# A change to a kernel

A Trainium2 kernel in Tile. Each change is traced through the code before it is run; then its result is given, and at the end why.

## The inputs

From the reference program:

~~~python
D_MODEL = 1024
BATCH = 1
SEQ = 1024
DEPTH = 1
D_CONV = D_MODEL // 2
CONV_WIDTH = 3
D_SSM = D_MODEL // 2
SSM_GROUP_DIM = 16
SSM_GROUPS = D_SSM // SSM_GROUP_DIM
SSM_STATE = 64
SSM_DT_MIN = 1e-3
SSM_DT_MAX = 1e-1
MLA_HEADS = 8
QK_NOPE = 64
QK_ROPE = 32
V_HEAD = 64
Q_LORA = D_MODEL // 4
KV_LORA = D_MODEL // 8
D_ATTN = MLA_HEADS * V_HEAD
ROPE_THETA = 10000.0
Q_BLOCK = 128
N_BRANCHES = 3
IN_MIX = 3 * D_CONV + D_SSM + Q_LORA + KV_LORA + QK_ROPE
N_IN = IN_MIX + N_BRANCHES * D_MODEL
IN_SPLITS = (
    D_CONV,
    2 * D_CONV,
    3 * D_CONV,
    3 * D_CONV + D_SSM,
    3 * D_CONV + D_SSM + Q_LORA,
    3 * D_CONV + D_SSM + Q_LORA + KV_LORA,
    IN_MIX,
    IN_MIX + D_MODEL,
    IN_MIX + 2 * D_MODEL,
)
N_EXPERTS = 32
N_EXPERT_GROUPS = 8
EXPERTS_PER_GROUP = N_EXPERTS // N_EXPERT_GROUPS
TOPK_GROUPS = 1
TOP_K = 2
D_EXPERT = D_MODEL // 4
EXPERT_BLOCK = 128
DEEPNORM_ALPHA = (2 * DEPTH) ** 0.25
DEEPNORM_BETA = (8 * DEPTH) ** -0.25
~~~

The reference program's inputs, by name, type and shape:

~~~text
x: float32 [1, 1024, 1024]
c: float32 [1, 1024]
positions: int32 [1, 1024]
w_ada: float32 [1, 1024, 6144]
b_ada: float32 [1, 6144]
w_in: float32 [1, 1024, 5536]
conv_w: float32 [1, 3, 512]
ssm_a_re: float32 [1, 32, 64]
ssm_a_im: float32 [1, 32, 64]
ssm_b_re: float32 [1, 32, 64, 16]
ssm_b_im: float32 [1, 32, 64, 16]
ssm_c_re: float32 [1, 32, 16, 64]
ssm_c_im: float32 [1, 32, 16, 64]
ssm_d: float32 [1, 512]
ssm_log_dt: float32 [1, 32]
ssm_w_glu: float32 [1, 512, 1024]
q_norm: float32 [1, 256]
w_uq: float32 [1, 256, 768]
kv_norm: float32 [1, 128]
w_uk: float32 [1, 128, 512]
w_uv: float32 [1, 128, 512]
w_up_conv: float32 [1, 512, 1024]
w_up_ssm: float32 [1, 512, 1024]
w_up_attn: float32 [1, 512, 1024]
w_o: float32 [1, 1024, 1024]
ln_g: float32 [1, 2, 1024]
ln_b: float32 [1, 2, 1024]
router_w: float32 [1024, 32]
router_bias: float32 [32]
exp_w1: float32 [1, 32, 1024, 256]
exp_w3: float32 [1, 32, 1024, 256]
exp_w2: float32 [1, 32, 256, 1024]
shared_w1: float32 [1, 1024, 256]
shared_w3: float32 [1, 1024, 256]
shared_w2: float32 [1, 256, 1024]
~~~

## The kernel

This version passes the check below. Parts that the changes do not touch are left out, as marked.

~~~python
import math
from contextlib import ExitStack
import numpy as np
import concourse.bass as bass
import concourse.tile as tile
from concourse import mybir
from concourse.masks import make_identity
F32 = mybir.dt.float32
F32R = mybir.dt.float32r
BF = mybir.dt.bfloat16
I32 = mybir.dt.int32
AF = mybir.ActivationFunctionType
ALU = mybir.AluOpType
AX = mybir.AxisListType
PSUM = bass.MemoryType.PSUM
DRAM = bass.MemoryType.DRAM
D = 1024
S = 1024
NT = S // 128
KT = D // 128
H = 8
DK = 96
E = 32
BLK = 128
MAXB = 2 * S // BLK + E - 1
# ... lines 26 to 31 stand in the diff
RMS_EPS = 1e-6
NEG = -1e30
MAGIC = 1.5 * 2.0 ** 23
def _parts(x, bits):
    out = []
    for _ in range(3):
        e = 2.0 ** (math.floor(math.log2(abs(x))) - bits + 1)
        out.append(math.floor(x / e) * e)
        x -= out[-1]
    return (*out, x)
PIO2 = _parts(math.pi / 2, 8)
INV_FREQ = np.float32(10000.0) ** (-np.arange(0, 32, 2, dtype=np.float32) / np.float32(32))
T_U, T_CQ, T_CKV, T_KR, T_CONV = 0, 4, 6, 7, 8
T_GC, T_GS, T_GA = 20, 28, 36
def bc(ap, axis, n):
    v = ap.unsqueeze(axis)
    shape = list(v.shape)
    shape[axis] = n
    return v.to_broadcast(shape)
class K:
# ... lines 52 to 57 left out
    def ps(self, tag):
        return self.psum.tile([128, 512], F32, name="ps_" + tag, tag=tag, bufs=self.banks[tag])
    def banks_for(self, **banks):
# ... lines 61 to 63 left out
        self.pst_ = self.ctx.enter_context(ExitStack())
        self.psum = self.pst_.enter_context(self.tc.tile_pool(name="psum", bufs=1, space=PSUM, reuse_waits="tile"))
        self.banks = banks
    def load(self, src, n=1024, pool=None):
        t = (pool or self.rawp).tile([128, 1024], F32, name="raw", tag="raw")
        self.nc.sync.dma_start(out=t[:, :n], in_=src)
        return t
    def split_into(self, hi, lo, src, hi_eng="act", lo_eng="dve"):
        nc = self.nc
        if hi_eng == "act":
            nc.scalar.copy(out=hi, in_=src)
        else:
            nc.vector.tensor_copy(out=hi, in_=src)
        e = nc.vector if lo_eng == "dve" else nc.gpsimd
        e.tensor_tensor(out=lo, in0=src, in1=hi.bitcast(F32), op=ALU.subtract)
    def split(self, src, n=1024, **kw):
        hi = self.whip.tile([128, 1024], F32R, name="whi", tag="whi")
        lo = self.whip.tile([128, 1024], F32R, name="wlo", tag="wlo")
        self.split_into(hi[:, :n], lo[:, :n], src[:, :n], **kw)
        return hi, lo
    def mm3(self, ps, wh, wl, xh, xl, first, last):
        mm = self.nc.tensor.matmul
        mm(ps, wl, xh, start=first, stop=False)
        mm(ps, wh, xl, start=False, stop=False)
        mm(ps, wh, xh, start=False, stop=last)
# ... lines 89 to 97 left out
    def proj(self, t, evac):
        raw = self.load(self.a["w_in"][t].rearrange("p k m -> p (k m)"))
        wh, wl = self.split(raw)
        for n in range(2):
            ps = self.ps("mm")
            for k in range(KT):
                self.mm3(ps, wh[:, k * 128:(k + 1) * 128], wl[:, k * 128:(k + 1) * 128],
                         self.hh[k][:, n * 512:(n + 1) * 512], self.hl[k][:, n * 512:(n + 1) * 512],
                         k == 0, k == KT - 1)
            evac(n, ps)
    def build(self):
        with ExitStack() as ctx:
# ... lines 110 to 112 left out
            pool = lambda st, name, **kw: st.enter_context(tc.tile_pool(name=name, bufs=1, reuse_waits="tile", **kw))
            self.dram = ctx.enter_context(tc.tile_pool(name="dram", bufs=1, space=DRAM))
# ... lines 115 to 119 left out
            self.sga, self.mgd = dt("sga", [KT, 128, S]), dt("mgd", [KT, 128, S])
            self.adad = dt("adad", [4, D])
            self.x1d, self.h2d, self.yd = dt("x1d", [S, D]), dt("h2d", [S, D]), dt("yd", [2 * S, D])
            stream, ear, ost, est, wst = (ctx.enter_context(ExitStack()) for _ in range(5))
# ... lines 124 to 148 left out
            for k in range(KT):
                raw = self.load(self.a["w_o"][k])
                self.nc.gpsimd.tensor_tensor(out=raw[:], in0=raw[:], in1=g1[:], op=ALU.mult)
                self.wo.append(self.pair(k))
                self.split_into(self.wo[k][:, 0], self.wo[k][:, 1], raw[:])
# ... lines 154 to 159 left out
            with ExitStack() as st:
                self.banks_for(tr=2, th=1, h=2, y=3)
# ... lines 162 to 166 left out
    def part(self, z, c):
        return self.mgp.tile([128, KT, 256], F32R, name=f"m{z}{c}", tag=f"m{z}{c}")
    def pair(self, n, dt=F32R):
        if isinstance(n, str):
            return self.mgp.tile([128, 2, D], dt, name="q" + n, tag="m" + n)
        return self.wop.tile([128, 2, D], dt, name=f"wo{n}", tag=f"wo{n}")
    def bslot(self, i, dt=F32):
        return self.basep.tile([128, D], dt, name=f"b{i}", tag=f"b{i}")
    def open_stream(self, st, side, raws, parts):
        self.rawp = st.enter_context(self.tc.tile_pool(name="rawp", bufs=raws, side=side, reuse_waits="tile"))
        self.whip = st.enter_context(self.tc.tile_pool(name="whip", bufs=parts, side=side, reuse_waits="tile"))
# ... lines 178 to 185 left out
    def ada_load(self, c, k, pool=None):
        src = self.a["w_ada"][k * 128:(k + 1) * 128, c * D:(c + 1) * D]
        if pool is None:
            return self.load(src)
        w = pool.tile([128, D], F32, name="wada", tag="wada", bufs=6)
        self.nc.sync.dma_start(out=w[:], in_=src)
# ... lines 192 to 199 left out
    def ada_col(self, out, acc, c, rows=128):
        ps = self.ps("mm")
        for j in range(8):
            self.nc.tensor.matmul(ps[:, j:j + 1], acc[:, j * 128:(j + 1) * 128], self.ones[0:rows, 0:1], start=True, stop=True)
        self.nc.vector.tensor_tensor(out=out, in0=ps[:, 0:8], in1=self.bcol[:, c * 8:c * 8 + 8], op=ALU.add)
    def mixer(self):
        tc, nc = self.tc, self.nc
        with ExitStack() as hs:
            hpool = hs.enter_context(tc.tile_pool(name="hpool", bufs=1, reuse_waits="tile"))
            self.hslot = lambda n, k, dt=F32R: hpool.tile([128, S], dt, name=f"{n}{k}", tag=f"{n[:2]}{k}")
            with ExitStack() as st:
                self.sgp = st.enter_context(tc.tile_pool(name="sgp", bufs=1, reuse_waits="tile"))
                self.s5p = st.enter_context(tc.tile_pool(name="s5p", bufs=1, reuse_waits="tile"))
                self.banks_for(mm=4, ss=4)
                with ExitStack() as s2:
                    self.s5t = s2.enter_context(tc.tile_pool(name="s5t", bufs=1, side="right", reuse_waits="tile"))
                    self.adap = s2.enter_context(tc.tile_pool(name="adap", bufs=1, reuse_waits="tile"))
# ... lines 217 to 222 left out
                with tc.tile_pool(name="s5q", bufs=1, reuse_waits="tile") as self.s5q:
                    prep = [self.s5_prep(q) for q in range(2)]
                    self.proj_u()
                    for q in range(4):
                        self.s5_run(q, prep[q])
                        if q < 2:
                            prep.append(self.s5_prep(q + 2))
# ... lines 230 to 232 left out
                with tc.tile_pool(name="qkv", bufs=1, reuse_waits="tile") as self.qkv:
                    self.proj_qkv()
                    self.gates_att(6, KT)
            with ExitStack() as st:
                self.brp = st.enter_context(tc.tile_pool(name="brp", bufs=1, reuse_waits="tile"))
                self.zst = st.enter_context(ExitStack())
                self.zp = self.zst.enter_context(tc.tile_pool(name="zp", bufs=1, side="right", reuse_waits="tile"))
                self.banks_for(mm=4, up=4)
# ... lines 241 to 255 left out
    def front(self):
        tc, nc, a, P = self.tc, self.nc, self.a, self.adap
        v, act = nc.vector, nc.scalar
        cT = P.tile([128, KT], F32, name="cT")
        act.dma_start(out=cT[:], in_=a["c"])
        xs = [self.hslot("hhx", i, F32) for i in range(NT)]
        for i in range(NT):
# ... lines 263 to 265 left out
        self.cond = self.cst.tile([128, KT], F32, name="cond")
        act.activation(out=self.cond[:], in_=cT[:], func=AF.Sigmoid)
        v.tensor_tensor(out=self.cond[:], in0=self.cond[:], in1=cT[:], op=ALU.mult)
        ht = [self.hslot("hlt", k, F32) for k in range(KT)]
        st = P.tile([128, 5, NT], F32, name="lnst")
        for h in range(2):
            hs = slice(4 * h, 4 * h + 4)
# ... lines 273 to 277 left out
            self.rsqrt(st[:, 2, hs], st[:, 1, hs], st[:, 3, hs], LN_EPS)
            v.scalar_tensor_tensor(out=st[:, 4, hs], in0=st[:, 0, hs], scalar=-1.0, in1=st[:, 2, hs], op0=ALU.mult, op1=ALU.mult)
            for i in range(4 * h, 4 * h + 4):
                act.activation(out=xs[i][:], in_=xs[i][:], func=AF.Identity, scale=st[:, 2, i:i + 1], bias=st[:, 4, i:i + 1])
            for k in range(KT):
# ... lines 283 to 287 left out
        pr = [self.ps("mm") for _ in range(2)]
        row, acc = P.tile([1, D], F32, name="arow"), P.tile([128, D], F32, name="acc")
        for k in range(KT):
            w = self.ada_load(0, k, P)
            for n in range(2):
                nc.tensor.matmul(pr[n][0:1, :], self.cond[:, k:k + 1], w[:, n * 512:(n + 1) * 512], start=k == 0, stop=k == KT - 1)
# ... lines 294 to 301 left out
        for k in range(KT):
            t = P.tile([128, S], F32, name="ht", tag="ht", bufs=2)
            act.activation(out=t[:], in_=ht[k][:], func=AF.Identity, scale=col[:, 8 + k:9 + k], bias=col[:, k:k + 1])
            self.hh.append(self.hslot("hh", k))
            self.hl.append(self.hslot("hl", k))
            self.split_into(self.hh[k][:], self.hl[k][:], t[:], hi_eng="dve")
# ... lines 308 to 327 left out
    def sincos(self, sin, cos, x, pool, shape, e):
# ... lines 329 to 334 left out
        src = x
        for part in PIO2:
            e.tensor_scalar(out=p[:], in0=k[:], scalar1=-part, scalar2=None, op0=ALU.mult)
            e.tensor_tensor(out=r[:], in0=src, in1=p[:], op=ALU.add)
            src = r[:]
# ... lines 340 to 376 left out
    def s5_params(self):
        nc, a, P = self.nc, self.a, self.s5p
# ... lines 379 to 389 left out
        nc.scalar.dma_start(out=pos[:], in_=bass.AP(a["positions"].tensor, 0, [[0, 16], [128, 8], [1, 128]]))
# ... lines 391 to 408 left out
        for dst, src in ((csd[0, 0:16], cs[:, 16:]), (csd[0, 16:32], cs[:, 16:]), (csd[1, 0:16], nsn[:]),
                         (csd[1, 16:32], sn[:, 16:])):
            nc.scalar.dma_start(out=dst.rearrange("f (b t) -> (f b) t", b=8), in_=src)
# ... lines 412 to 429 left out
        for i in range(9):
            src, dst = max(0, i - 3), max(0, i - 2)
            s0, s1, d0, d1 = z[:, src, 0], z[:, src, 1], z[:, dst, 0], z[:, dst, 1]
# ... lines 433 to 459 left out
        for g in range(2):
            sl = slice(64 * g, 64 * g + 64)
# ... lines 462 to 467 left out
        nc.gpsimd.affine_select(out=self.dmask[96:128, :], in_=self.dmask[96:128, :], pattern=[[-1, 16]],
                                compare_op=ALU.is_equal, fill=0.0, base=-16, channel_multiplier=1)
# ... lines 470 to 480 left out
    def proj_qkv(self):
# ... lines 482 to 493 left out
        for n in range(2):
            sl = slice(n * 512, (n + 1) * 512)
# ... lines 496 to 508 left out
        def evac(n, ps):
            sl = slice(n * 512, (n + 1) * 512)
# ... lines 511 to 518 left out
    def s5_prep(self, q):
# ... lines 520 to 522 left out
        pr = slice(4 * q, 4 * q + 4)
# ... lines 524 to 571 left out
    def s5_run(self, q, mats):
# ... lines 573 to 607 left out
        py = [self.ps("ss"), self.ps("ss")]
        for g in range(4):
# ... lines 610 to 613 left out
            for z in range(2):
                for h in range(2):
                    sl = slice(64 * h, 64 * h + 64)
# ... lines 617 to 627 left out
    def up(self, src, m, hi, lo, evac):
        if m % 2 == 0:
            raw = self.load(src[m // 2].rearrange("p m k f -> p (m k f)"))
            self.upw = self.split(raw)
        wh, wl = (w[:, (m % 2) * 512:(m % 2 + 1) * 512] for w in self.upw)
        for n in range(2):
            ps = self.ps("up")
            sl = slice(n * 512, (n + 1) * 512)
            for k in range(4):
                ks = slice(k * 128, (k + 1) * 128)
                self.mm3(ps[:], wh[:, ks], wl[:, ks], hi[:, k, sl], lo[:, k, sl], k == 0, k == 3)
            evac(n, ps)
    def gate(self, t, pool=None):
        sg = (pool or self.brp).tile([128, S], F32, name="sg", tag="sg", bufs=2)
        def evac(n, ps):
            self.nc.scalar.activation(out=sg[:, n * 512:(n + 1) * 512], in_=ps[:], func=AF.Sigmoid)
        self.proj(t, evac)
        return sg
    def branches(self):
        nc, P = self.nc, self.brp
        v = nc.vector
        mg = [P.tile([128, S], F32, name=f"mg{m}") for m in range(KT)]
# ... lines 650 to 653 left out
        for t in range(4):
# ... lines 655 to 659 left out
            def evac_c(n, ps, gx=gx):
                sl = slice(2 + n * 512, 2 + (n + 1) * 512)
                v.tensor_tensor(out=gx[:, sl], in0=ps[:], in1=gx[:, sl], op=ALU.mult)
            def evac_b(n, ps, gx=gx, cv=cv, t=t):
                sl = slice(n * 512, (n + 1) * 512)
# ... lines 665 to 670 left out
                self.split_into(ah[:, t, sl], al[:, t, sl], cv[:, sl])
# ... lines 672 to 674 left out
        for m in range(KT):
            sg = self.gate(T_GC + m)
            def evac(n, ps, m=m, sg=sg):
                sl = slice(n * 512, (n + 1) * 512)
# ... lines 679 to 681 left out
        for t in range(4):
# ... lines 683 to 686 left out
            self.split_into(gh[:, t], gl[:, t], g[:], hi_eng="dve")
        z = self.zp.tile([128, 4, S], F32, name="z")
        for t in range(4):
            pv = []
            self.up(self.a["w_glu"], 2 * t, gh, gl, lambda n, ps: pv.append(ps))
            def evac(n, ps, t=t, pv=pv):
                sl = slice(n * 512, (n + 1) * 512)
                nc.scalar.activation(out=z[:, t, sl], in_=ps[:], func=AF.Sigmoid)
# ... lines 695 to 697 left out
        for t in range(4):
            self.split_into(zh[:, t], zl[:, t], z[:, t])
        self.zst.close()
        self.early()
        for m in range(KT):
            sg = self.gate(T_GS + m)
            def evac(n, ps, m=m, sg=sg):
                sl = slice(n * 512, (n + 1) * 512)
# ... lines 706 to 709 left out
    def early(self):
        P = self.ear.enter_context(self.tc.tile_pool(name="earp", bufs=1, side="right", reuse_waits="tile"))
        two = lambda n: [P.tile([128, S], F32R, name=n + z) for z in "hl"]
        self.ukv, self.ckv = two("ukv"), two("ckv")
        for (hi, lo), src in ((self.ukv, self.a["w_ukv"]), (self.ckv, self.cqd[2])):
            self.split_into(hi[:], lo[:], self.load(src)[:])
    def attention(self):
        nc, P, a = self.nc, self.att, self.a
# ... lines 718 to 720 left out
        vh, vl = f("vh", NT, 512, dt=F32R), f("vl", NT, 512, dt=F32R)
        for i in range(NT):
            ps = self.ps("S")
            ts = slice(i * 128, (i + 1) * 128)
            self.mm3(ps[:], ckh[:, ts], ckl[:, ts], ukvh[:, 512:], ukvl[:, 512:], True, True)
            self.split_into(vh[:, i], vl[:, i], ps[:])
# ... lines 727 to 729 left out
        for src, hi, lo in ((a["w_uq"][0].rearrange("p h k m -> p (h k m)"), fl(uqh, 0), fl(uql, 0)),
                            (self.cqd[0], ch[:, 0], cl[:, 0]), (self.cqd[1], ch[:, 1], cl[:, 1]),
                            (a["w_uq"][1].rearrange("p h k m -> p (h k m)"), fl(uqh, 1), fl(uql, 1))):
            self.split_into(hi, lo, self.load(src)[:])
# ... lines 734 to 737 left out
        for i in range(2):
            nc.gpsimd.memset(msk[i][:], 0.0)
            nc.gpsimd.affine_select(out=msk[i][:], in_=msk[i][:], pattern=[[-1, 256]], compare_op=ALU.is_ge,
                                    fill=NEG, base=128 * i, channel_multiplier=1)
# ... lines 742 to 745 left out
        for i in range(2):
            self.split_into(kh[i][64:128, :], kl[i][64:128, :], krt[64:128, :])
        scale = DK ** -0.5
        for h in range(H):
# ... lines 750 to 752 left out
            for n in range(2):
                sl = slice(n * 512, (n + 1) * 512)
                ps = self.ps("G")
                for k in range(2):
                    self.mm3(ps[:], uqh[:, h, k], uql[:, h, k], ch[:, k, sl], cl[:, k, sl], k == 0, k == 1)
                qf = f("qf", 512, tag="qf", bufs=2)
                v.tensor_tensor(out=qf[:], in0=ps[:], in1=tab[:, sl], op=ALU.mult)
                self.split_into(qh[:, sl], ql[:, sl], qf[:], lo_eng="pool")
                ps = self.ps("G")
                self.mm3(ps[0:64, :], ukvh[:, h * 64:(h + 1) * 64], ukvl[:, h * 64:(h + 1) * 64],
                         ckh[:, sl], ckl[:, sl], True, True)
                self.split_into(kh[st][0:64, sl], kl[st][0:64, sl], ps[0:64, :])
            for c in range(4):
# ... lines 766 to 768 left out
                for qi in range(2):
                    qs = slice((2 * c + qi) * 128, (2 * c + qi + 1) * 128)
# ... lines 771 to 773 left out
                    for j, (k0, k1) in enumerate(pieces):
                        ps = self.ps("S")
                        last = k1 == nk
                        self.mm3(ps[:, :k1 - k0], qh[:, qs], ql[:, qs], kh[st][:, k0:k1], kl[st][:, k0:k1], True, not last)
                        if last:
                            pe.matmul(ps[:, nk - 256 - k0:nk - k0], self.identb[:], msk[qi][:], start=False, stop=True)
                        v.tensor_reduce(out=sm[:, j:j + 1], in_=ps[:, :k1 - k0], axis=AX.X, op=ALU.max)
                        pss.append(ps)
# ... lines 782 to 784 left out
                    for j, (k0, k1) in enumerate(pieces):
# ... lines 786 to 791 left out
                    prob.append(p)
                po = self.ps("O")
                rows = slice(0, 64) if st == 0 else slice(64, 128)
                vs = slice(h * 64, (h + 1) * 64) if st == 0 else slice((h - 1) * 64, (h + 1) * 64)
                mo = 64 if st == 0 else 128
                for kp in range(c + 1):
                    pt = self.ps("T")
                    for k2 in range(2):
                        ks = slice((2 * kp + k2) * 128, (2 * kp + k2 + 1) * 128)
                        for qi in range(2):
                            pe.transpose(pt[:, k2 * 256 + qi * 128:k2 * 256 + qi * 128 + 128], prob[qi][:, ks], self.ident[:])
                    ph = f("ph", 512, dt=F32R, tag="ph", bufs=3)
                    pl = f("pl", 512, dt=F32R, tag="pl", bufs=3)
                    self.split_into(ph[:], pl[:], pt[:])
                    for k2 in range(2):
                        kt = 2 * kp + k2
                        xs = slice(k2 * 256, (k2 + 1) * 256)
                        self.mm3(po[0:mo, 0:256], vh[:, kt, vs], vl[:, kt, vs], ph[:, xs], pl[:, xs], kt == 0, kt == 2 * c + 1)
                act.copy(out=self.o[rows, h // 2, c * 256:(c + 1) * 256], in_=po[rows, 0:256])
        self.dump("o", self.o[:])
    def merge(self):
        nc, P = self.nc, self.mrp
        v = nc.vector
        ah, al = P.tile([128, 4, S], F32R, name="oh"), P.tile([128, 4, S], F32R, name="ol")
        for t in range(4):
            self.split_into(ah[:, t], al[:, t], self.o[:, t])
        for m in range(KT):
# ... lines 819 to 822 left out
            def evac(n, ps, m=m, sg=sg, mg=mg):
                sl = slice(n * 512, (n + 1) * 512)
                v.tensor_tensor(out=sg[:, sl], in0=ps[:], in1=sg[:, sl], op=ALU.mult)
                nc.gpsimd.tensor_tensor(out=mg[:, sl], in0=mg[:, sl], in1=sg[:, sl], op=ALU.add)
                for c in range(2 * n, 2 * n + 2):
                    self.split_into(self.mh[c][:, m], self.ml[c][:, m], mg[:, c * 256:(c + 1) * 256])
            self.up(self.a["w_up_attn"], m, ah, al, evac)
        self.dump("mg2", self.mh[0][:].bitcast(F32))
    def row_bc(self, pool, name, src):
        t = pool.tile([128, D], F32, name=name)
        self.nc.scalar.dma_start(out=t[:], in_=src.partition_broadcast(128))
        return t
    def norm_stats(self, xs, st, pool):
# ... lines 836 to 838 left out
        for i, x in enumerate(xs):
# ... lines 840 to 849 left out
    def ffn(self, wst):
        tc, nc, a = self.tc, self.nc, self.a
        P = wst.enter_context(tc.tile_pool(name="shp", bufs=1, reuse_waits="tile"))
        self.router(P)
        self.banks_for(mm=4, tr=2, lg=1, pr=1)
        with tc.tile_pool(name="pst", bufs=1, reuse_waits="tile") as self.pst:
            self.rows = [self.row_bc(self.pst, n, src) for n, src in (
                ("lg", a["ln_g"][0:1, :]), ("lb", a["ln_b"][0:1, :]), ("sc2", self.adad[2:3, :]), ("sh2", self.adad[1:2, :]))]
            nc.gpsimd.tensor_scalar(out=self.rows[2][:], in0=self.rows[2][:], scalar1=1.0, scalar2=None, op0=ALU.add)
            self.th, self.tl = [], []
            self.post(0)
            self.post(1)
            self.logits(P, 0)
            w = [self.shared_w(P, 0, i, [self.bslot(4 + 2 * i + z, F32R)[:] for z in range(2)]) for i in range(2)]
            self.post(2)
            self.logits(P, 1)
            self.post(3)
        if self.stop == "post":
            return
        rst = wst.enter_context(ExitStack())
# ... lines 870 to 879 stand in the diff
                nc.sync.dma_start(out=self.wraw[z][q][:].rearrange("p k n -> p (k n)"), in_=a["exp"][FIRST[z], q])
        for i in range(2):
# ... lines 882 to 890 stand in the diff
            self.dump("idx", self.idx[:])
            self.dump("be", self.be[:])
            for i in range(NT):
                self.dump(f"base{i}", self.base[i][:])
            return
        P = self.ctx.enter_context(tc.tile_pool(name="rt2", bufs=1, side="right", reuse_waits="tile"))
        self.rows2 = [g2, *(self.row_bc(P, n, a[k][1:2, :]) for n, k in (("lg2", "ln_g"), ("lb2", "ln_b")))]
    def router(self, P):
        nc, a = self.nc, self.a
        self.rw = [P.tile([128, KT, E], F32R, name="rw" + z) for z in "hl"]
        raw = P.tile([128, D], F32, name="shraw", tag="shraw")
        nc.sync.dma_start(out=raw[:, :KT * E], in_=a["router_w"].rearrange("p k e -> p (k e)"))
        fl = lambda t: t[:].rearrange("p k e -> p (k e)")
        self.split_into(fl(self.rw[0]), fl(self.rw[1]), raw[:, :KT * E])
        self.rbias = self.rt.tile([128, E], F32, name="rbias")
        nc.scalar.dma_start(out=self.rbias[:], in_=a["router_bias"].partition_broadcast(128))
        self.s = self.rt.tile([128, NT, E], F32, name="s")
        self.h2 = {}
    def post(self, c):
        nc, P, a = self.nc, self.pst, self.a
        v = nc.vector
        lg, lb, sc2, sh2 = self.rows
        for i in (2 * c, 2 * c + 1):
# ... lines 914 to 916 left out
            ts = slice((i % 2) * 128, (i % 2) * 128 + 128)
            for n in range(2):
                ps = self.ps("mm")
                sl = slice(n * 512, (n + 1) * 512)
                for k in range(KT):
                    self.mm3(ps[:], self.mh[c][:, k, ts], self.ml[c][:, k, ts],
                             self.wo[k][:, 0, sl], self.wo[k][:, 1, sl], k == 0, k == KT - 1)
                v.scalar_tensor_tensor(out=r[:, sl], in0=r[:, sl], scalar=ALPHA, in1=ps[:], op0=ALU.mult, op1=ALU.add,
# ... lines 925 to 927 left out
            nc.sync.dma_start(out=self.x1d[i * 128:(i + 1) * 128, :], in_=r[:])
# ... lines 929 to 932 left out
            nc.sync.dma_start(out=self.h2d[i * 128:(i + 1) * 128, :], in_=h2[:])
    def logits(self, P, c):
        nc = self.nc
        v, act, pe = nc.vector, nc.scalar, nc.tensor
        th, tl = self.part("h", c), self.part("l", c)
        self.th.append(th)
        self.tl.append(tl)
        for k in range(0, KT, 2):
            ps = self.ps("tr")
            for k2 in range(2):
                for i in range(2):
                    pe.transpose(ps[:, k2 * 256 + i * 128:k2 * 256 + i * 128 + 128],
                                 self.h2[2 * c + i][:, (k + k2) * 128:(k + k2 + 1) * 128], self.ident[:])
            self.split_into(th[:, k:k + 2], tl[:, k:k + 2], ps[:].rearrange("p (k t) -> p k t", k=2))
        ps = self.ps("lg")
        for k in range(KT):
            self.mm3(ps[0:E, 0:256], self.rw[0][:, k], self.rw[1][:, k], th[:, k], tl[:, k], k == 0, k == KT - 1)
        lt = P.tile([E, 256], F32, name="lt", tag="lt", bufs=1)
        v.tensor_copy(out=lt[:], in_=ps[0:E, 0:256])
        ps = self.ps("lg")
        for i in range(2):
            pe.transpose(ps[:, i * E:(i + 1) * E], lt[:, i * 128:(i + 1) * 128], self.ident[0:E, 0:E])
        act.activation(out=self.s[:, 2 * c:2 * c + 2].rearrange("p i e -> p (i e)"), in_=ps[:, :2 * E], func=AF.Sigmoid)
    def shared_w(self, P, f, w, parts):
        raw = P.tile([128, D], F32, name="shraw", tag="shraw")
# ... lines 958 to 979 stand in the diff
        g2 = self.row_bc(self.rt, "g2", self.adad[3:4, :])
        hh, w2 = [], []
        for f in range(2):
            raw = P.tile([128, D], F32, name="shraw", tag="shraw")
            nc.sync.dma_start(out=raw[:], in_=a["sh2w"][f])
# ... lines 985 to 991 stand in the diff
            if i % 2 == 0:
                x1 = self.pair(i // 2 % 2, F32)
                nc.sync.dma_start(out=x1[:], in_=self.x1d[i * 128:(i + 2) * 128, :].rearrange("(i p) d -> p i d", p=128))
            base = self.bslot(i)
            self.base.append(base)
            ts = slice(i * 128, (i + 1) * 128)
            for n in range(2):
                sl = slice(n * 512, (n + 1) * 512)
                ps = self.ps("mm")
                for f in range(2):
# ... lines 1002 to 1028 stand in the diff
                    self.ex_w(b0, 1, 2, 3)
# ... lines 1030 to 1046 stand in the diff
                                   in_=self.a["exp"][bass.ds(e, 1), q].rearrange("z p n -> (z p) n"))
        self.last_load = d.ins
    def ex_w(self, b, *qs):
        for q in qs:
            if (b, q) in self.ew:
                continue
            tg = "wa" if q < 4 else "wb"
            w = self.ew[b, q] = self.pair(SLOTS[tg][self.turn[tg] % len(SLOTS[tg])])
            self.turn[tg] += 1
            self.split_into(w[:, 0], w[:, 1], self.wraw[b % 2][q // 2][:, q % 2])
    def ex_x(self, b):
        for n in range(2):
            x = self.ex[b, n] = [self.exp.tile([128, 512], F32R, name="x" + z, tag="x" + z, bufs=3) for z in "hl"]
            ps = self.ps("tr")
            for k in range(4):
                self.nc.tensor.transpose(ps[:, k * 128:(k + 1) * 128],
                                         self.xg[b % 2][:, (4 * n + k) * 128:(4 * n + k + 1) * 128], self.ident[:])
            self.split_into(x[0][:], x[1][:], ps[:])
    def ex_up(self, b, ps, n):
        xh, xl = self.ex.pop((b, n))
        for k in range(4 * n, 4 * n + 4):
            w = self.ew[b, k // 2]
            xs, ws = slice((k % 4) * 128, (k % 4) * 128 + 128), slice((k % 2) * 512, (k % 2) * 512 + 512)
            self.mm3(ps[:], xh[:, xs], xl[:, xs], w[:, 0, ws], w[:, 1, ws], k == 0, k == KT - 1)
    def ex_mid(self, b):
        hd = self.eh.pop(b)
        pt = self.ps("th")
        for k in range(2):
            self.nc.tensor.transpose(pt[:, k * 128:(k + 1) * 128], hd[:, k * 128:(k + 1) * 128], self.ident[:])
        self.eh[b] = [self.exp.tile([128, 256], F32R, name="h" + z, tag="h" + z, bufs=1) for z in "hl"]
        self.split_into(self.eh[b][0][:], self.eh[b][1][:], pt[:, :256])
    def ex_down(self, b):
        nc, P = self.nc, self.exp
        hh, hl = self.eh.pop(b)
        w = [self.ew.pop((b, q)) for q in (4, 5)]
        y = P.tile([128, D], F32, name="y", tag="y", bufs=1)
        ps = [self.ps("y") for _ in range(2)]
        for k in range(2):
            ks = slice(k * 128, (k + 1) * 128)
            for n in range(2):
                sl = slice(n * 512, (n + 1) * 512)
                self.mm3(ps[n][:], hh[:, ks], hl[:, ks], w[k][:, 0, sl], w[k][:, 1, sl], k == 0, k == 1)
        for n in range(2):
            nc.scalar.activation(out=y[:, n * 512:(n + 1) * 512], in_=ps[n][:], func=AF.Copy, scale=self.roww[:, b:b + 1])
        nc.gpsimd.indirect_dma_start(out=self.yd[:], in_=y[:], in_offset=None,
                                     out_offset=bass.IndirectOffsetOnAxis(ap=self.idx[:, 1, b:b + 1], axis=0),
                                     bounds_check=2 * S - 1, oob_is_err=False)
    def block(self, b, first, last):
        v, act = self.nc.vector, self.nc.scalar
        if b + 2 < MAXB:
            self.fetch(b + 2)
        self.ex_w(b, 4, 5)
        if b + 2 < MAXB:
            self.fetch_w(b + 2, 2)
        if not last:
            self.ex_w(b + 1, 0)
        ps = self.ps("h")
# ... lines 1104 to 1109 left out
        if not last:
            self.ex_w(b + 1, 1, 2, 3)
        hd = self.eh[b] = self.exp.tile([128, 256], F32, name="hd", tag="hd", bufs=1)
        act.activation(out=hd[:], in_=ps[:, :256], func=AF.Sigmoid)
# ... lines 1114 to 1120 left out
    def final(self, P):
        nc = self.nc
        v, pe = nc.vector, nc.tensor
        (g2, lg, lb), ys = self.rows2, []
        for i in range(NT):
            ys.append([P.tile([128, D], F32, name=f"fy{k}", tag=f"fy{k}", bufs=NT) for k in range(2)])
# ... lines 1127 to 1129 left out
        for i in range(NT):
            if i % 4 == 0:
                st = P.tile([128, 6, 4], F32, name="fst", tag="fst", bufs=2)
                v.memset(st[:, 1], 0.0)
                sts.append(st)
            r = ys[i][0]
            if i % 2 == 0:
                for n in range(2):
                    sl = slice(n * 512, (n + 1) * 512)
# ... lines 1139 to 1141 left out
                    v.tensor_tensor(out=r[:, sl], in0=ps[:], in1=g2[:, sl], op=ALU.mult)
            else:
                nc.gpsimd.tensor_tensor(out=r[:], in0=r[:], in1=ys[i][1][:], op=ALU.add)
                v.tensor_tensor(out=r[:], in0=r[:], in1=g2[:], op=ALU.mult)
            v.scalar_tensor_tensor(out=r[:], in0=r[:], scalar=1.0, in1=self.base[i][:], op0=ALU.mult, op1=ALU.add,
# ... lines 1147 to 1149 left out
        for i in range(NT):
# ... lines 1151 to 1153 left out
class Route:
    def __init__(self, k, P):
        self.k, self.nc, self.P = k, k.nc, P
# ... lines 1157 to 1159 left out
        gp.iota(self.iot[:], pattern=[[1, 128]], base=0, channel_multiplier=0, allow_small_or_imprecise_dtypes=True)
        gp.iota(self.pcol[:], pattern=[[1, 1]], base=0, channel_multiplier=1, allow_small_or_imprecise_dtypes=True)
# ... lines 1162 to 1165 left out
        gp.affine_select(out=self.ltri[:], in_=self.onesb[:], pattern=[[1, 128]], compare_op=ALU.is_gt, fill=0.0, base=0,
# ... lines 1167 to 1171 left out
        self.oh = f("oh", 2, NT, 32)
        self.A, self.Ac = f("A", NT, 32, dt=BF), f("Ac", NT + 1, 32, dt=BF)
        gp.memset(self.Ac[:, 0], 0.0)
        k.wts = f("wts", 2, NT, pool=k.rt)
# ... lines 1176 to 1182 left out
    def red(self, o, x, op):
        self.nc.vector.tensor_reduce(out=o, in_=x, axis=AX.X, op=op)
# ... lines 1185 to 1192 left out
    def pick(self, i0, i1):
        k, pe, tt, red = self.k, self.nc.tensor, self.tt, self.red
        n, sl = i1 - i0, slice(i0, i1)
        f = lambda nm, *sh: self.f(f"{nm}{i0}", *sh)
        s, oh, wts = k.s[:, sl], self.oh[:, :, sl], k.wts[:, :, sl]
        sel = f("sel", n, 32)
        tt(sel[:], s, bc(k.rbias[:], 1, n), ALU.add)
        g4 = sel[:].rearrange("p i (g k) -> p i g k", k=4)
        m1, m2, n1, n2 = (f(x, n, 8) for x in ("m1", "m2", "n1", "n2"))
        tt(m1[:], g4[:, :, :, 0], g4[:, :, :, 1], ALU.max)
        tt(n1[:], g4[:, :, :, 0], g4[:, :, :, 1], ALU.min)
        tt(m2[:], g4[:, :, :, 2], g4[:, :, :, 3], ALU.max)
        tt(n2[:], g4[:, :, :, 2], g4[:, :, :, 3], ALU.min)
        tt(n1[:], n1[:], n2[:], ALU.max)
        tt(n2[:], m1[:], m2[:], ALU.min)
        tt(n1[:], n1[:], n2[:], ALU.max)
        tt(m1[:], m1[:], m2[:], ALU.max)
        tt(m1[:], m1[:], n1[:], ALU.add)
        mx, cand = f("mx", n), f("cand", n, 32)
        self.first(m2[:], m1[:], 8, n1[:], mx[:])
        self.ts(n1[:], m2[:], -NEG, NEG, ALU.mult, ALU.add)
        tt(g4, g4, bc(m2[:], 3, 4), ALU.mult)
        tt(g4, g4, bc(n1[:], 3, 4), ALU.add)
        self.first(oh[:, 0], sel[:], 32, cand[:], mx[:])
        self.nc.vector.scalar_tensor_tensor(out=sel[:], in0=oh[:, 0], scalar=4 * NEG, in1=sel[:], op0=ALU.mult, op1=ALU.add)
        self.first(oh[:, 1], sel[:], 32, cand[:], mx[:])
        tt(self.A[:, sl], oh[:, 0], oh[:, 1], ALU.add)
        for i in range(i0, i1):
            tt(self.Ac[:, i + 1], self.Ac[:, i], self.A[:, i], ALU.add)
        if i1 == NT:
            pe.matmul(self.pr[:, 256:288], self.onesb[:], self.Ac[:, NT], start=True, stop=True)
        for i in range(i0, i1):
            pe.matmul(self.pr[:, i * 32:(i + 1) * 32], self.ltri[:], self.A[:, i], start=True, stop=False)
            pe.matmul(self.pr[:, i * 32:(i + 1) * 32], self.onesb[:], self.Ac[:, i], start=False, stop=True)
        ws = f("ws", 2, n, 32)
        for c in range(2):
            tt(ws[:, c], oh[:, c], s, ALU.mult)
        red(wts, ws[:], ALU.add)
        tt(mx[:], wts[:, 0], wts[:, 1], ALU.add)
        self.nc.vector.reciprocal(out=mx[:], in_=mx[:])
        tt(wts, wts, bc(mx[:], 1, 2), ALU.mult)
    def rows(self):
# ... lines 1235 to 1238 left out
        nb, m, t = f("nb", 32), f("multi", 32), f("tot", 2, 32)
        be, bs = f("bend", 32), f("bst", 32)
        ts(nbi[:], pr[:, 256:288], float(BLK - 1), None, ALU.add)
        ts(nbi[:], nbi[:], 7, None, ALU.arith_shift_right)
        v.tensor_copy(out=nb[:], in_=nbi[:])
        v.scalar_tensor_tensor(out=m[:], in0=nb[:], scalar=2.0, in1=nb[:], op0=ALU.is_ge, op1=ALU.mult)
        v.tensor_tensor_scan(out=t[:, 0], data0=self.one[:], data1=m[:], initial=0.0, op0=ALU.mult, op1=ALU.add)
        tt(m[:], nb[:], m[:], ALU.subtract)
# ... lines 1247 to 1249 left out
        v.scalar_tensor_tensor(out=be[:], in0=nb[:], scalar=2.0, in1=m[:], op0=ALU.is_ge, op1=ALU.mult)
        tt(be[:], be[:], t[:, 1], ALU.add)
        tt(bs[:], be[:], nb[:], ALU.subtract)
# ... lines 1253 to 1256 left out
        k.be = f("be", 2 * MAXB + 1, dt=I32, pool=rt)
        w, par, half, live, ld, jb = (f(n, MAXB) for n in ("ivw", "par", "half", "live", "ldf", "jb"))
        ec, at, isat = f("ec", 2), f("at", MAXB, dt=BF), f("isat", MAXB, dt=BF)
        pi_ = f("pi_", MAXB, dt=I32)
        v.tensor_copy(out=pi_[:], in_=self.iot[:, :MAXB])
        ts(pi_[:], pi_[:], 1, None, ALU.bitwise_and)
        v.tensor_copy(out=par[:], in_=pi_[:])
        tt(half[:], self.iot[:, :MAXB], par[:], ALU.subtract)
# ... lines 1265 to 1267 left out
        ts(w[:], half[:], -2.0, hf[:, 1:2], ALU.mult, ALU.add)
        tt(w[:], w[:], par[:], ALU.mult)
        tt(jb[:], w[:], half[:], ALU.add)
        for z, x in enumerate((bs, be)):
            v.scalar_tensor_tensor(out=m[0:E], in0=x[0:E], scalar=1.0, in1=k.ident[0:E, 0:E], op0=ALU.mult, op1=ALU.mult,
                                   accum_out=ec[0:E, z:z + 1])
        ts(at[0:E], jb[0:E], ec[0:E, 0:1], None, ALU.is_ge)
        v.scalar_tensor_tensor(out=isat[0:E], in0=jb[0:E], scalar=ec[0:E, 1:2], in1=at[0:E], op0=ALU.is_lt, op1=ALU.mult)
        pe.matmul(pr[:, 288:288 + MAXB], self.eid[0:E, :], isat[0:E], start=True, stop=True)
        v.tensor_copy(out=w[:], in_=pr[:, 288:288 + MAXB])
        v.tensor_copy(out=k.be[:, :MAXB], in_=w[:])
        for z in range(2):
            ts(ld[:, z:z + 1], w[:, z:z + 1], float(FIRST[z]), None, ALU.not_equal)
        tt(ld[:, 2:], w[:, 2:], w[:, :-2], ALU.not_equal)
# ... lines 1282 to 1287 stand in the diff
        dst = f("dst", 2, NT)
        tt(cand[:], self.oh[:], bc(rk[:], 1, 2), ALU.mult)
        red(dst[:], cand[:], ALU.add)
        di, dj, dk = f("di", 16, dt=I32), f("dj", 16, dt=I32), f("dk", 16, dt=I32)
        rr, rb, mx2, rbb = f("rr", 16, dt=BF), f("rb", 16), f("mx2", 16), f("rbb", 16, dt=BF)
        v.tensor_copy(out=di[:], in_=dst[:].rearrange("p k i -> p (k i)"))
        ts(dj[:], di[:], BLK - 1, None, ALU.bitwise_and)
        ts(dk[:], di[:], 7, None, ALU.arith_shift_right)
        v.tensor_copy(out=rr[:], in_=dj[:])
        v.tensor_copy(out=rb[:], in_=dk[:])
        ts(mx2[:], rb[:], -4.0, hf[:, 2:3], ALU.mult, ALU.add)
        v.scalar_tensor_tensor(out=mx2[:], in0=rb[:], scalar=hf[:, 0:1], in1=mx2[:], op0=ALU.is_ge, op1=ALU.mult)
        v.scalar_tensor_tensor(out=rbb[:], in0=rb[:], scalar=2.0, in1=mx2[:], op0=ALU.mult, op1=ALU.add)
        R = f("R", 16, 128, dt=BF)
        B = f("B", 16, 6, MAXB, dt=BF)
        wp, wr = f("wp", 3, 16, dt=BF), f("wr", 2, 16)
        src = k.wts[:].rearrange("p k i -> p (k i)")
        for z in range(3):
            gp.tensor_copy(out=wp[:, z], in_=src)
            if z < 2:
                gp.tensor_tensor(out=wr[:, z], in0=src, in1=wp[:, z], op=ALU.subtract)
                src = wr[:, z]
        tt(B[:, :, 0], bc(self.iotb[:, :MAXB], 1, 16), bc(rbb[:], 2, MAXB), ALU.is_equal)
        tt(B[:, :, 1], B[:, :, 0], bc(self.iotb[:, :16], 2, MAXB), ALU.mult)
        ts(B[:, :, 2], B[:, :, 0], self.pcol[:], None, ALU.mult)
        tt(R[:], bc(self.iotb[:], 1, 16), bc(rr[:], 2, 128), ALU.is_equal)
        for z in range(3):
            gp.tensor_tensor(out=B[:, :, 3 + z], in0=B[:, :, 0], in1=bc(wp[:, z], 2, MAXB), op=ALU.mult)
        pi = k.ps("tr")
        n = 3 * MAXB
# ... lines 1318 to 1323 stand in the diff
        pen, u = f("pen", MAXB), f("ivu", MAXB)
        ts(pen[:], iv[:, 0], -float(2 ** 20), float(2 ** 20), ALU.mult, ALU.add)
        tt(pen[:], pen[:], iv[:, 2], ALU.add)
        v.scalar_tensor_tensor(out=u[:], in0=iv[:, 1], scalar=128.0, in1=pen[:], op0=ALU.mult, op1=ALU.add)
        ts(pen[:], iv[:, 1], 8.0, -1024.0, ALU.is_ge, ALU.mult)
        tt(k.idx[:, 0], u[:], pen[:], ALU.add)
        v.tensor_copy(out=k.idx[:, 1], in_=u[:])
        k.roww = f("roww", MAXB, pool=rt)
        ws = f("roww2", MAXB)
# ... lines 1333 to 1338 stand in the diff
    r = {}
    r["x"] = c(g["x"][0])
    r["c"] = c(g["c"][0].reshape(KT, 128).T)
    r["w_ada"] = c(g["w_ada"][0])
    r["b_ada"] = c(g["b_ada"][0].reshape(48, 128).T)
    w = g["w_in"][0]
    cols = []
    for t in range(4):
        cols.append(np.arange(1536 + 128 * t, 1664 + 128 * t))
    for t in range(3):
        cols.append(np.arange(2048 + 128 * t, 2176 + 128 * t))
    kr = np.arange(2432, 2464)
    sw = np.concatenate([kr[16:], kr[:16]])
    cols.append(np.concatenate([sw, sw, kr, kr]))
    for t in range(4):
        for b in range(3):
            cols.append(np.arange(512 * b + 128 * t, 512 * b + 128 * t + 128))
    for t in range(24):
        cols.append(np.arange(2464 + 128 * t, 2592 + 128 * t))
    w = w.reshape(KT, 128, -1)
# ... lines 1359 to 1374 left out
    tiles = lambda w, m: w.reshape(w.shape[0] // 128, 128, -1)[:, :, m * 128:(m + 1) * 128].transpose(1, 0, 2)
    twos = lambda w, order: c(np.stack([np.stack([tiles(w, m) for m in order[i:i + 2]], 1)
                                        for i in range(0, len(order), 2)]))
    for k in ("w_up_conv", "w_up_ssm", "w_up_attn"):
        r[k] = twos(g[k][0], range(KT))
# ... lines 1380 to 1383 left out
    r["w_o"] = c(g["w_o"][0].reshape(KT, 128, D))
    r["ln_g"], r["ln_b"] = c(g["ln_g"][0]), c(g["ln_b"][0])
    r["router_w"] = c(g["router_w"].reshape(KT, 128, E).transpose(1, 0, 2))
    r["router_bias"] = c(g["router_bias"].reshape(1, E))
# ... lines 1388 to 1391 left out
    w13 = w13.reshape(E, 4, 2, 128, 512).transpose(0, 1, 3, 2, 4).reshape(E, 4, 128, 1024)
    ex = np.concatenate([w13, g["exp_w2"][0].reshape(E, 2, 128, D)], 1)
    r["exp"] = c(ex.reshape(E, 3, 2, 128, D).transpose(0, 1, 3, 2, 4).reshape(E, 3, 128, 2 * D))
# ... lines 1395 to 1407 left out
~~~

## The check

Each version is built for the chip and then run in the instruction-level simulator with its race detector on. The run must end, and the outputs must be finite and agree with the reference within bounds. A version can fail by a data race, a semaphore race, a deadlock, NaN or inf, wrong values, a read of memory that it has not written, or a refusal by the build. The simulator fills memory that was never written with NaN and refuses most reads of bytes that still belong to an earlier tile. Tile gives a tile its slot at its first write; tiles of one tag take their slots in the order in which the code first writes them, while other ready work may be reordered; a deadlock over slots is found when the kernel is built. The race detector takes semaphore waits and drains, with what follows from them, as order. Queue order serves between TensorE's matmuls and transposes, except in the row-tile case below; on another engine it does not order a compute instruction's write after an earlier compute instruction's read, whatever the distance. It also counts as data races, when nothing orders them, two engines on one PSUM bank and 32-partition quadrant, reads included; two matmuls from different row tiles of one tiling mode into one bank and quadrant; and two Pool instructions in which different Q7 cores both read or both write the same 16 partitions, the cores being counted from each operand's start partition. A wait on an engine's compute instruction covers its earlier compute instructions. Most reads of SBUF or PSUM bytes last written under another tensor's name are refused, padding included.

## Change 1, to the kernel above

~~~diff
--- before.py
+++ after.py
@@ -26,6 +26,7 @@
 MANUAL = {mybir.EngineType.PE, mybir.EngineType.Activation, mybir.EngineType.DVE}
 FIRST = (0, E - 1)
 SLOTS = {"wa": ["h2", "l2", "h3", "l3", 0, 1], "wb": ["h0", "l0", "h1", "l1"]}
+PROLOGUE = ((0, 0), (0, 1), (0, 2, 3), (1, 4), (0, 4), (0, 5), (1, 5), (1, 0, 1))
 STRETCH = (0, 32, 34, 38, MAXB)
 ALPHA = 2.0 ** 0.25
 LN_EPS = 1e-5
@@ -870,10 +871,6 @@
         R = Route(self, rst.enter_context(tc.tile_pool(name="rtp", bufs=1, reuse_waits="tile")))
         self.logits(P, 2)
         R.pick(0, 6)
-        with tc.high_priority():
-            self.logits(P, 3)
-            R.pick(6, 8)
-            R.rows()
         self.wraw = [[self.pair(2 + 3 * z + q, F32) for q in range(3)] for z in range(2)]
         for z in range(2):
             for q in range(3):
@@ -882,9 +879,19 @@
             t = self.pair(i)
             w.append(self.shared_w(P, 1, i, [t[:, z] for z in range(2)]))
         hs = [self.bslot(i) for i in range(2)]
-        for n in range(2):
-            self.shared_up(w, hs, n)
-        g2 = self.shared_down(P, hs)
+        rows = R.rows()
+        with tc.manual_schedule(engines={mybir.EngineType.DVE}):
+            self.logits(P, 3)
+            self.shared_up(w, hs, 0, 0)
+            R.pick(6, 8)
+            self.shared_up(w, hs, 0, 1)
+            next(rows)
+            self.shared_up(w, hs, 1, 0)
+            next(rows)
+            self.exp_start()
+            self.shared_up(w, hs, 1, 1)
+            next(rows)
+            g2 = self.shared_down(P, hs)
         wst.close()
         if self.stop == "shared":
             self.dump("wts", self.wts[:])
@@ -958,22 +965,20 @@
         self.nc.sync.dma_start(out=raw[:], in_=self.a["sh13"][2 * f + w].rearrange("p k m -> p (k m)"))
         self.split_into(parts[0], parts[1], raw[:])
         return parts
-    def shared_up(self, w, hs, n):
+    def shared_up(self, w, hs, n, f):
         v, act = self.nc.vector, self.nc.scalar
-        sl = slice(n * 512, (n + 1) * 512)
-        for f in range(2):
-            pa = []
-            for wh, wl in w[2 * f:2 * f + 2]:
-                ps = self.ps("mm")
-                for c in (2 * n, 2 * n + 1):
-                    for k in range(KT):
-                        ks = slice(k * 128, (k + 1) * 128)
-                        self.mm3(ps[:, (c % 2) * 256:(c % 2) * 256 + 256], wh[:, ks], wl[:, ks],
-                                 self.th[c][:, k], self.tl[c][:, k], k == 0, k == KT - 1)
-                pa.append(ps)
-            act.activation(out=hs[f][:, sl], in_=pa[0][:], func=AF.Sigmoid)
-            v.tensor_tensor(out=hs[f][:, sl], in0=pa[0][:], in1=hs[f][:, sl], op=ALU.mult)
-            v.tensor_tensor(out=hs[f][:, sl], in0=pa[1][:], in1=hs[f][:, sl], op=ALU.mult)
+        sl, pa = slice(n * 512, (n + 1) * 512), []
+        for wh, wl in w[2 * f:2 * f + 2]:
+            ps = self.ps("mm")
+            for c in (2 * n, 2 * n + 1):
+                for k in range(KT):
+                    ks = slice(k * 128, (k + 1) * 128)
+                    self.mm3(ps[:, (c % 2) * 256:(c % 2) * 256 + 256], wh[:, ks], wl[:, ks],
+                             self.th[c][:, k], self.tl[c][:, k], k == 0, k == KT - 1)
+            pa.append(ps)
+        act.activation(out=hs[f][:, sl], in_=pa[0][:], func=AF.Sigmoid)
+        v.tensor_tensor(out=hs[f][:, sl], in0=pa[0][:], in1=hs[f][:, sl], op=ALU.mult)
+        v.tensor_tensor(out=hs[f][:, sl], in0=pa[1][:], in1=hs[f][:, sl], op=ALU.mult)
     def shared_down(self, P, hs):
         nc, a = self.nc, self.a
         v = nc.vector
@@ -985,7 +990,7 @@
             nc.gpsimd.tensor_tensor(out=raw[:], in0=raw[:], in1=g2[:], op=ALU.mult)
             for dst, src, n in ((w2, raw, "hl"[f] + "0"), (hh, hs[f], "hl"[f] + "1")):
                 t = self.pair(n)
-                self.split_into(t[:, 0], t[:, 1], src[:])
+                self.split_into(t[:, 0], t[:, 1], src[:], lo_eng="pool")
                 dst.append(t)
         self.base = []
         for i in range(NT):
@@ -1002,27 +1007,30 @@
                     self.mm3(ps[:], hh[f][:, 0, ts], hh[f][:, 1, ts], w2[f][:, 0, sl], w2[f][:, 1, sl], f == 0, f == 1)
                 v.scalar_tensor_tensor(out=base[:, sl], in0=x1[:, i % 2, sl], scalar=ALPHA, in1=ps[:],
                                        op0=ALU.mult, op1=ALU.add)
+            self.ex_w(*PROLOGUE[i])
         return g2
+    def exp_start(self):
+        nc = self.nc
+        self.turn = {"wa": 0, "wb": 0}
+        self.ew, self.ex, self.eh = {}, {}, {}
+        self.last_load = None
+        self.nb = nc.values_load(self.be[0:1, 2 * MAXB:2 * MAXB + 1], min_val=0, max_val=MAXB)
+        for b in range(2):
+            self.fetch_reg(b)
+            for q in range(3):
+                self.fetch_w(b, q)
     def experts(self, P):
         tc, nc = self.tc, self.nc
+        self.exp = P
         self.xg = [P.tile([128, D], F32, name=f"xg{i}") for i in range(2)]
-        for x in self.xg:
+        for b, x in enumerate(self.xg):
             nc.gpsimd.memset(x[:], 0.0)
-        self.exp, self.last_load = P, None
-        self.turn = {"wa": 0, "wb": 0}
-        self.ew, self.ex, self.eh = {}, {}, {}
-        nb = nc.values_load(self.be[0:1, 2 * MAXB:2 * MAXB + 1], min_val=0, max_val=MAXB)
-        for b in range(2):
-            self.fetch(b)
-            self.fetch_w(b, 2)
+            self.gather(b)
         with ExitStack() as arms:
             for b0, b1 in zip(STRETCH, STRETCH[1:]):
                 if b0:
-                    arms.enter_context(tc.If(nb > b0))
+                    arms.enter_context(tc.If(self.nb > b0))
                     self.last_load = None
-                else:
-                    self.ex_w(0, *range(6))
-                    self.ex_w(1, 0, 1, 4, 5)
                 with tc.manual_schedule(engines=MANUAL):
                     self.ex_w(b0, 0)
                     self.ex_x(b0)
@@ -1030,17 +1038,21 @@
                     for b in range(b0, b1):
                         self.block(b, b == b0, b == b1 - 1)
     def fetch(self, b):
-        nc = self.nc
         with ExitStack() as st:
             if self.last_load is not None:
                 st.enter_context(self.tc.issue_after(self.last_load))
-            self.reg = (nc.sync.value_load(self.be[0:1, b:b + 1], min_val=0, max_val=E - 1),
-                        nc.sync.value_load(self.be[0:1, MAXB + b:MAXB + b + 1], min_val=0, max_val=1))
+            self.fetch_reg(b)
             for q in range(2):
                 self.fetch_w(b, q)
-        nc.gpsimd.indirect_dma_start(out=self.xg[b % 2][:], out_offset=None, in_=self.h2d[:],
-                                     in_offset=bass.IndirectOffsetOnAxis(ap=self.idx[:, 0, b:b + 1], axis=0),
-                                     bounds_check=S - 1, oob_is_err=False)
+        self.gather(b)
+    def fetch_reg(self, b):
+        sync = self.nc.sync
+        self.reg = (sync.value_load(self.be[0:1, b:b + 1], min_val=0, max_val=E - 1),
+                    sync.value_load(self.be[0:1, MAXB + b:MAXB + b + 1], min_val=0, max_val=1))
+    def gather(self, b):
+        self.nc.gpsimd.indirect_dma_start(out=self.xg[b % 2][:], out_offset=None, in_=self.h2d[:],
+                                          in_offset=bass.IndirectOffsetOnAxis(ap=self.idx[:, 0, b:b + 1], axis=0),
+                                          bounds_check=S - 1, oob_is_err=False)
     def fetch_w(self, b, q):
         e, ld = self.reg
         d = self.nc.sync.dma_start(out=self.wraw[b % 2][q][:].rearrange("p k n -> p (k n)"), cond=ld,
@@ -1282,6 +1294,7 @@
         ts(live[:], self.iot[:, :MAXB], tot, None, ALU.is_lt)
         tt(k.be[:, MAXB:2 * MAXB], ld[:], live[:], ALU.mult)
         v.tensor_copy(out=k.be[:, 2 * MAXB:], in_=tot)
+        yield
         ts(bs[:], bs[:], float(BLK), None, ALU.mult)
         rk, cand = f("rk", NT, 32), f("rkc", 2, NT, 32)
         tt(rk[:], pr[:, 0:256].rearrange("p (i e) -> p i e", i=NT), bc(bs[:], 1, NT), ALU.add)
@@ -1318,6 +1331,7 @@
         for sl in (slice(0, n), slice(n, 2 * n)):
             for i in range(16):
                 pe.matmul(pi[:, sl], R[:, i], B[:, i].rearrange("p z b -> p (z b)")[:, sl], start=i == 0, stop=i == 15)
+        yield
         iv = f("iv", 3, MAXB)
         v.tensor_copy(out=iv[:], in_=pi[:, :n].rearrange("p (z b) -> p z b", z=3))
         k.idx = f("idx", 2, MAXB, dt=I32, pool=rt)
@@ -1333,6 +1347,7 @@
         v.tensor_copy(out=ws[:], in_=pi[:, n:n + MAXB])
         tt(ws[:], pi[:, n + MAXB:n + 2 * MAXB], ws[:], ALU.add)
         tt(k.roww[:], pi[:, n + 2 * MAXB:2 * n], ws[:], ALU.add)
+        yield
 def host(inputs):
     g = {k: np.asarray(v) for k, v in inputs.items()}
     c = np.ascontiguousarray
~~~

### Trace

1. Hunks, in order.
 - `PROLOGUE`: eight argument tuples for `ex_w`, one per token tile i.
 - `ffn` top: the high-priority block with `logits(P, 3)`, `R.pick(6, 8)`, `R.rows()` goes.
 - `ffn` middle: `rows` becomes a generator, advanced three times. Everything from `logits(P, 3)` to `shared_down` sits under `tc.manual_schedule(engines={mybir.EngineType.DVE})`, with `exp_start` inside.
 - `shared_up`: takes one f per call; two `mm` banks each.
 - `shared_down`: low halves move to Pool; `self.ex_w(*PROLOGUE[i])` is added at the end of each of the eight i trips (tags `mh*`, `ml*`, `wo*`).
 - `exp_start`, `experts`, `fetch`, `fetch_reg`, `gather`: weight prefetch of blocks 0 and 1 is moved forward; the token gather stays in `experts`.
 - `Route.rows`: three `yield`s.

2. Generator. Does `rows` run to its end? There are three `yield`s and three `next(rows)`. The first stops after `k.be` is written, the second after the `pi` matmuls, and the third after `k.roww`. Nothing follows the third `yield`, so all of the body is emitted before `wst.close()`. `R.pick(6, 8)`, which fills `pr[:, 256:288]`, comes before the first `next`. Closed.

3. `exp_start` reads `self.be[0:1, 2 * MAXB:2 * MAXB + 1]` and entries b and MAXB + b. All are written in the first section of `rows` (`v.tensor_copy(out=k.be[:, 2 * MAXB:], in_=tot)` is the last). `exp_start` follows the second `next`, so the writers are earlier. `fetch_w` writes `self.wraw[b % 2][q]`, created before the block and filled by the plain load from `a["exp"][FIRST[z], q]`. A conditional load that is skipped therefore leaves written bytes. Closed.

4. `self.exp` is used by `ex_x`, `ex_mid`, `ex_down` and `block`, and is set at the top of `experts`. `ex_w` does not use it: it needs `self.ew`, `self.turn`, `self.wraw`, all set by `exp_start`. `self.xg` is only used by `gather`, after `self.xg = [...]`. Names hold.

5. `shared_up` under DVE order. Call (0, 0) takes two `mm` banks, and its two multiplies on DVE release them. Call (0, 1) takes two more, (1, 0) reuses the first two, and (1, 1) the others. Each waits only for earlier DVE work. For n = 1 the inputs include th[3], tl[3], written by `logits(P, 3)`, earlier in DVE order. No cycle here.

6. Pool split in `shared_down`: `split_into(t[:, 0], t[:, 1], src[:], lo_eng="pool")` has sources `raw` and `hs[f]`, both in SBUF; no PSUM operand reaches Pool, which has no PSUM port. Legal.

7. Who owns which slots in `shared_down`? The tuple gives w2 the name `"hl"[f] + "0"` and hh `"hl"[f] + "1"`. So w2[0] = "h0", hh[0] = "h1", w2[1] = "l0", hh[1] = "l1", in tags `mh0`, `mh1`, `ml0`, `ml1`. Their previous tiles th[0], th[1], tl[0], tl[1] end with the `shared_up` calls. Each is read at every i by `self.mm3(ps[:], hh[f][:, 0, ts], hh[f][:, 1, ts], w2[f][:, 0, sl], ...)`, hence until the matmuls of i = 7.

8. How many slots has tag `mh0`? The line that makes `mgp` is left out. One tile is 2 · 1024 · 4 = 8 KiB per partition. There are eight `m` tags, eight `wo` tags and eight 4 KiB base slots: 64 + 64 + 32 = 160 KiB at one slot each. A second slot for `mgp` would give 224 KiB, above the roughly 208 KiB usable that the Trainium skill's SBUF page states. So one slot each.

9. `PROLOGUE` by hand, with `SLOTS["wa"]` = h2, l2, h3, l3, 0, 1 and `SLOTS["wb"]` = h0, l0, h1, l1:
 - i = 0: (0, 0), q = 0, wa turn 0, h2. th[2] was last read by `shared_up(..., 1, 1)`. Free.
 - i = 1: (0, 1), l2. Free.
 - i = 2: (0, 2, 3), h3 and l3. Free.
 - i = 3: (1, 4), q = 4, wb turn 0, **h0**. This is w2[0]'s slot.
 - i = 4: (0, 4), l0; i = 5: (0, 5), h1; i = 6: (1, 5), l1. All are still in use.
 - i = 7: (1, 0, 1), slots 0 and 1, the x1 pairs. x1 in `wo0` was last read at i = 5, in `wo1` at i = 7, both before.

10. Does the i = 3 trip merely wait, or close a cycle? `ex_w` calls `self.split_into(w[:, 0], w[:, 1], ...)` with defaults: ScalarE copies to the high half, then DVE subtracts into the low half. The copy is the tile's first write, so it must get slot `mh0`, and waits for the release of w2[0], which needs the matmuls of i = 7. The DVE subtract reads the copy's result, so it waits as well. In program order it stands after i = 3's two `scalar_tensor_tensor` and before those of i = 4, and the manual schedule holds DVE to that order.

11. Can the PE reach i = 7 without that DVE work? `banks_for(mm=4, ...)` gives four `mm` banks, two taken per i. Trips 0 to 3 are evacuated by DVE before the subtract. Trips 4 and 5 then fill all four banks. Trip 6, n = 0 needs the bank of trip 4, n = 0, which is released by trip 4's `scalar_tensor_tensor` on DVE, behind the subtract. So the matmuls of i = 6 and i = 7 cannot run.

12. The cycle: DVE subtract of (1, 4) → ScalarE copy → release of w2[0] → matmuls of i = 7 → an `mm` bank → `scalar_tensor_tensor` of i = 4 → DVE subtract of (1, 4). Does any line break it? `if (b, q) in self.ew: continue` does not skip it, as (1, 4) is new. Before the change `ex_w(0, *range(6))` came after `shared_down`, when all eight trips were already emitted, so no such cycle was possible.

13. Remaining places. Block 0 later calls `ex_w(1, 1, 2, 3)`: q = 2, 3 take wa turns 6 and 7, h2 and l2 again, as before the change. `fetch(2)` comes inside `block(0, ...)`, after the splits of wraw[0]. Nothing faulty there.

14. Weighing. The one fault is the ring in step 12, which does not depend on timing: every schedule that keeps DVE in program order meets it, and slot allocation happens at build time, so the build should find it before anything runs. The body of `manual_schedule` is not printed; only a looser meaning of it would let the version through. Forecast: a deadlock over slot `mh0`, reported during scheduling.

Verdict before the run: it deadlocks (chance of passing: 6 in 100).

### Result

The version deadlocked.

~~~text
DeadlockException: Deadlock detected!
Tile ql0_10193 (needed by I-10194, InstTensorCopy from kernel.py::75) is waiting for a slot of tag 'ml0' of pool 'mgp' (bufs=1); all of that tag's slots are held by ql0_10081.
Tile qh1_10213 (needed by I-10214, InstTensorCopy from kernel.py::75) is waiting for a slot of tag 'mh1' of pool 'mgp' (bufs=1); all of that tag's slots are held by qh1_10075.
Tile qh0_10171 (needed by I-10172, InstTensorCopy from kernel.py::75) is waiting for a slot of tag 'mh0' of pool 'mgp' (bufs=1); all of that tag's slots are held by qh0_10072.
Tile ql1_10235 (needed by I-10236, InstTensorCopy from kernel.py::75) is waiting for a slot of tag 'ml1' of pool 'mgp' (bufs=1); all of that tag's slots are held by ql1_10084.
Tile wo0_10255 (needed by I-10256, InstTensorCopy from kernel.py::75) is waiting for a slot of tag 'wo0' (without tag= or offset=, a tile's tag is its name) of pool 'wop' (bufs=1); all of that tag's slots are held by wo0_10174.
Tile wo1_10258 (needed by I-10259, InstTensorCopy from kernel.py::75) is waiting for a slot of tag 'wo1' (without tag= or offset=, a tile's tag is its name) of pool 'wop' (bufs=1); all of that tag's slots are held by wo1_10216.
Tile ps_mm_10219 (needed by I-10220, InstMatmult from kernel.py::87) is waiting for a slot of tag 'mm' of pool 'psum' (bufs=4); all of that tag's slots are held by ps_mm_10177, ps_mm_10185, ps_mm_10197, ps_mm_10205.
If the tiles on a line above must be live at the same time, raise bufs= for their tag or give some of them another tag.
  line 1419, in kernel: with tile.TileContext(nc, schedule_with_timeline_sim=True) as tc:
~~~

## Trying a fix

Steps 9 to 12 found it: qh0_10171 is (1, 4), refused mh0 by qh0_10072, w2[0]; ps_mm_10219 is trip 6, refused by four banks of trips 4 and 5. The ql0, qh1 and ql1 lines are the same slip: every wb split must follow trip 7.

~~~diff
--- before.py
+++ after.py
@@ -27,5 +27,5 @@
 FIRST = (0, E - 1)
 SLOTS = {"wa": ["h2", "l2", "h3", "l3", 0, 1], "wb": ["h0", "l0", "h1", "l1"]}
-PROLOGUE = ((0, 0), (0, 1), (0, 2, 3), (1, 4), (0, 4), (0, 5), (1, 5), (1, 0, 1))
+PROLOGUE = ((0, 0), (0, 1), (0, 2, 3), (0,), (0,), (0,), (0,), (1, 0, 1))
 STRETCH = (0, 32, 34, 38, MAXB)
 ALPHA = 2.0 ** 0.25
@@ -1009,4 +1009,6 @@
                                        op0=ALU.mult, op1=ALU.add)
             self.ex_w(*PROLOGUE[i])
+        for b in range(2):
+            self.ex_w(b, 4, 5)
         return g2
     def exp_start(self):
~~~

The four wb splits now follow every DVE evacuation, so trip 7 can finish and release h0, l0, h1 and l1. Tuples `(0,)` split nothing; wa turns stay unchanged, and wb turns return to block order, as before the change. No tile or byte is added. The remaining risk is a second fault, hidden by the deadlock, in the earlier register loads or the DVE-ordered region. Chance of passing: 82 in 100.

The patched version passed the check.

The run confirms that moving the wb splits behind the token loop removes the deadlock; their order was not tested alone, and nothing ran on a chip. The patch cures the fault, giving up their place between trips. "every wb split must follow trip 7" is too strong: `(0, 5)` and `(1, 5)` closed no ring of their own, since trips 4 and 5 free their banks before those subtracts.

## Why change 1 failed

The deciding rule, from the message and the code: a DVE instruction that waits for a slot must not stand ahead of DVE work that the release of the slot's holder needs, where `manual_schedule` keeps DVE in program order. In the kernel before the change, `self.ex_w(0, *range(6))` and `self.ex_w(1, 0, 1, 4, 5)` came after all eight trips, so every evacuation stood ahead of the splits.

On a chip. The build stops while the instructions are being ordered, so no program exists and nothing reaches a chip.

The trace in hindsight. Steps 9 to 12 decided it.

Step 4 makes two false statements. First, it says `self.xg` "is only used by `gather`". `ex_x` also reads it, in `self.xg[b % 2][:, ...]`. It does not touch the outcome, since `ex_x` is called inside `experts` after `self.xg = [...]`. Second, it counts `self.wraw` among the names set by `exp_start`; `ffn` sets it before the block, as step 3 has it, and `exp_start` only loads into it. The name still exists when `ex_w` runs, so this does not touch the outcome either.

Step 8 inferred one slot per tag from a space sum, the pool's line being left out; the message prints bufs=1. Steps 10, 11 and 14 rested on `manual_schedule` keeping DVE in program order, its body not printed; the deadlock fits that, and so does the pass of the patched version. Step 14 calls the ring of step 12 the one fault and so misses a second ring of the same kind. The subtract of `(0, 4)` waits for `l0`, held by w2[1] until trip 7, and stands ahead of the evacuations of trips 5 and 6. With the two banks of trip 4 taken by trip 6, trip 7 has no bank until one of those evacuations runs, so moving `(1, 4)` alone would have left a deadlock. The patch moves both, and its run showed no further fault.

To carry over. When weight splits are moved into a loop whose engine order is fixed, list for each one the tile that holds its slot and that tile's last reader; if that reader cannot run until work that stands behind the split on the split's own engine is done, such as the evacuation that frees a PSUM bank, the build deadlocks.
